# A change to a kernel

A Trainium2 kernel in raw Bass. Each change is traced through the code before it is run; then its result is given, and at the end why.

## The inputs

From the reference program:

~~~python
D_MODEL = 1024
BATCH = 1
SEQ = 256
DEPTH = 2
GRID_W = 64
CTX_LEN = 256
EPS = 1e-6
N_MOD = 6
MLA_HEADS = 4
Q_LORA = 256
KV_LORA = 128
QK_NOPE = 64
QK_ROPE = 32
V_HEAD = 64
MLA_WIDTH = MLA_HEADS * V_HEAD
MLA_SCALE = (QK_NOPE + QK_ROPE) ** -0.5
ROPE_THETA = 10000.0
Q_BLOCK = 128
SC_WIDTH = 256
SC_KERNEL = 3
SSD_HEADS = 8
SSD_HEAD_DIM = 64
SSD_WIDTH = SSD_HEADS * SSD_HEAD_DIM
SSD_GROUPS = 2
SSD_STATE = 64
SSD_CONV = 3
SSD_CHUNK = 128
SSD_GN = SSD_GROUPS * SSD_STATE
SSD_XBC = SSD_WIDTH + 2 * SSD_GN
D_MIX = MLA_WIDTH + SC_WIDTH + SSD_WIDTH
IN_MLA = Q_LORA + KV_LORA + QK_ROPE
IN_SC = 3 * SC_WIDTH
IN_SSD = SSD_WIDTH + SSD_XBC + 2 * SSD_HEADS
D_IN = IN_MLA + IN_SC + IN_SSD
D_FF = 4 * D_MODEL
HEAD_DIM = 64
PLE_DIM = 256
BLOCK = 128
N_MIXERS = 3
LN_EPS = 1e-5
DEEPNORM_ALPHA = (2 * DEPTH) ** 0.25
DEEPNORM_BETA = (8 * DEPTH) ** -0.25
A_GROUPS = ((128, 1), (512, 4), (2048, 16))
A_HEADS = D_MODEL // HEAD_DIM
A_WIDTH = A_HEADS * HEAD_DIM
def setup_inputs(seed=0):
    out = dict(first_inputs(seed))
    for name, value in second_inputs(seed + 1).items():
        if name != "x":
            out[name + "_2"] = value
    return out
def setup_inputs(seed=0):
    import zlib
    import numpy as np
    out = dict(_drawn_inputs(seed))
    spreads = {}
    factors = {'ctx': 4.209,
     'mla_q_norm': 8.0,
     'w_uq': 3.072,
     'mla_kv_norm': 8.0,
     'ssd_conv_b': 8.0,
     'ssd_d': 30.777,
     'b_sinks_2': 8.0,
     'ssd_a_log': 7.032,
     'ssd_dt_bias': 2.987,
     'ssd_norm': 3.229}
    for name, (base, spread) in spreads.items():
        noise = np.random.default_rng([zlib.crc32(name.encode()), seed]).standard_normal(out[name].shape)
        drawn = base * np.exp(spread * noise) if base else spread * noise
        out[name] = jnp.asarray(drawn.astype(out[name].dtype))
    for name, factor in factors.items():
        out[name] = (out[name] * factor).astype(out[name].dtype)
    return out
~~~

## The kernel

This version passes the check below. Parts that the changes do not touch are left out, as marked.

~~~python
import math
import numpy as np
import concourse.bass as bass
from concourse import mybir
F32 = mybir.dt.float32
F32R = mybir.dt.float32r
ALU = mybir.AluOpType
ACT = mybir.ActivationFunctionType
AX = mybir.AxisListType
P = 128
D = 1024
KC = D // P
SEQ = 256
# ... lines 14 to 34 left out
RAW_SLOTS, HALF_SLOTS = 3, 4
# ... lines 36 to 98 left out
    def tick(self, *keys):
        self.n += 1
        Signal.newest[0] = self
        for k in keys:
            self.mine[k] = self.n
        return self.sem, 1
    def at(self, key):
        return self.counts[key] if self.counts is not None else 1
# ... lines 107 to 109 left out
    def wait_ge(self, signal, value):
        if value > self.reached.get(signal.name, 0):
            self.reached[signal.name] = value
            self.engine.wait_ge(signal.sem, value)
class Unit:
    def __init__(self, kind, loads, n, key, id, blocks, x, t=None):
        self.kind, self.loads, self.n, self.key, self.id = kind, loads, n, key, id
# ... lines 117 to 120 left out
        self.sid = None
        self.by_k = key in [(0, 'kv'), (1, 'kv'), (0, 0, 0), (1, 0, 0)]
        self.alone = False
        self.bank = None
        self.halves = None
def build(nc, A, out, counts):
# ... lines 127 to 139 left out
    s_cos2 = signal("cos2")
# ... lines 141 to 227 left out
    s_rope2 = signal("rope2")
    s_rs = signal("rs")
    s_s2 = signal("s2")
    s_sc = signal("sc")
    s_sg = signal("sg")
    s_sh2 = signal("sh2")
    s_sin2 = signal("sin2")
# ... lines 235 to 275 left out
    def at(name, shape, offset, dt=F32):
        return nc.alloc_sbuf_tensor_at(name, shape, dt, offset=offset).ap()
# ... lines 278 to 300 left out
    rope = place("rope_sb", [P, 2, SEQ])
# ... lines 302 to 376 left out
    SH, RR, YA, AP_, AZ, AQ, AK, AV = [SH0, SH1], [RR0, RR1], [YA0, YA1], [AP0, AP1], [AZ0, AZ1], [AQ0, AQ1], [AK0, AK1], [AV0, AV1]
    banks = [nc.alloc_psum_tensor(f"bank{i}", [P, 512], F32).ap() for i in range(4)]
    wide = nc.alloc_psum_tensor("bank45", [P, 1024], F32).ap()
    banks += [wide[:, 0:512], wide[:, 512:1024]]
    wide_odd = nc.alloc_psum_tensor("bank67", [P, 1024], F32).ap()
# ... lines 382 to 392 left out
    units, steps = [], []
    def fm(w, rows, col, n, blocks, kind, key, x, t, between=None, more=()):
        cols = [(col, n), *more]
        n = sum(m for _, m in cols)
        loads, at_ = [], 0
        for c, m in cols:
            loads.append((0, 8 * n, at_, m, w[rows:rows + D, c:c + m].rearrange("(k p) n -> p k n", p=P)))
            at_ += m
        u = Unit(kind, loads, n, key, len(units), blocks, x, t)
        units.append(u)
        unit_steps(u, between)
    opened = []
# ... lines 405 to 427 left out
    two = [(0, P), (P, P)]
# ... lines 429 to 437 left out
    def lone_mod(l, m, bank=None):
        u = without_step(mod_units, l, m, m + 1)
        u.alone, u.bank = True, bank
        return u
    def w_in_units(l, opening):
# ... lines 443 to 446 left out
        fm(w, 0, COL_XBC + 512, 256, two, "win", (l, "bc"), x, [ALL] * 2)
        fm(w, 0, COL_XBC, 256, two, "win", (l, "xs0"), x, [ALL] * 2)
        steps.append(("mla_square", l))
        fm(w, 0, COL_XBC + 256, 256, two, "win", (l, "xs1"), x, [ALL] * 2)
        steps.append(("mla_norm", l))
        fm(w, 0, COL_GC, 256, two, "win", (l, "gc"), x, [t1] * 2)
        fm(w, 0, COL_VAL, 256, two, "win", (l, "val"), x, [t1] * 2)
# ... lines 454 to 456 left out
        fm(w, 0, COL_GB, 256, two, "win", (l, "gb"), x, [t1] * 2)
        fm(w, 0, COL_Z, 256, two, "win", (l, "z0"), x, [t1] * 2)
        steps.append(("ssd_cs", l))
        steps.append(("short_conv", l))
        fm(w, 0, COL_Z + 256, 256, two, "win", (l, "z1"), x, [t1] * 2)
# ... lines 462 to 480 left out
    steps.append(("split_hi", 1))
    steps.append(("mod_mm", m[2]))
    steps.append(("norm", 0, "mix", (0, 1), 1))
    steps.append(("split_to", 3))
# ... lines 485 to 508 left out
    for u in (u_kv, u_q):
        u.first_half_done = None
        u.halves = (3, 4)
        steps.append(("unit", u))
    fill = [(0, i) for i in range(8, 24)] + [(1, i) for i in range(0, 24)]
    def gap_units(first, second):
        u0 = without_step(*first)
# ... lines 516 to 519 left out
        u0.halves, u1.halves = (3, 4), (3, 4)
# ... lines 521 to 549 left out
    for l in range(LAYERS):
# ... lines 551 to 580 left out
        for i in range(4):
            fm(A["w_out"][l], 0, 256 * i, 256, two, "wout", (l, i), ("y", l), [t1] * 2)
            filler(40 if i == 0 else 0, (l, 20))
        steps.append(("mod_flush",))
        def ff1_unit(g, i):
            fm(A["w_ff1"][l], 0, g * D + 256 * i, 256, two, "ff1", (l, g, i), ("h", l, "ffn"), [t1] * 2)
# ... lines 587 to 593 left out
        steps.append(("mod_fuse", l, "g2"))
        for g in range(4):
            for i in range(2 if g == 0 else 0, 4):
                ff1_unit(g, i)
            for i in range(4):
                fm(A["w_ff2"][l], g * D, 256 * i, 256, two, "ff2", (l, g, i), ("f", l, g), [t1] * 2)
                filler(1, (l + 1, 8))
        steps.append(("mod_flush",))
        u0, u1, made = gap_units((kv_unit, 1), (q_unit, 1)) if l == 0 else (None, None, [])
        gap_post(l, "ffn", made)
    seq2 = [(0, SEQ)] * 2
    steps.append(("split2", 0))
    aw = A["a_w_in_2"][0]
# ... lines 607 to 631 stand in the diff
            for hq in range(4):
                us = [(3 * g * D + off + 256 * hq, "a" + what, g) for g in range(3) for what, off in (("q", 0), ("k", D))]
# ... lines 634 to 653 stand in the diff
        proj_unit(i, 1)
        steps.append(("ln", i))
        for j in range(4):
            fm(A["ple_w_gate_2"][i], 0, 256 * j, 256, two, "gate", (i, j), ("g2", i), seq2)
    steps.append(("out",))
    slot_due = [0] * RAW_SLOTS
    for u in units:
        slot_due[u.id % RAW_SLOTS] += 16 * len(u.loads)
        u.raw_due = slot_due[u.id % RAW_SLOTS]
    split_units = [u for u in units if u.kind != "mod"]
    for n, u in enumerate(split_units):
        u.sid = n
    for u in units:
        u.halves_next = 2 * sum(v.id <= u.id + 1 for v in split_units) - 1
        u.halves_ahead = u.halves_next + sum(v.id == u.id + 2 for v in split_units)
        if u.halves is not None:
            u.halves_next, u.halves_ahead = (2 * u.sid + n for n in u.halves)
    N_HALF = 2 * len(split_units)
    mods = [u.key for u in units if u.kind == "mod"]
    mod_no = {key: n for n, key in enumerate(mods)}
    last_win = {u.key[0]: u.id for u in units if u.kind == "win"}
    mla_last = {l: (l, MLA_HEADS - 1, 1) for l in range(LAYERS)}
    mod_step = {st[1].key: n for n, st in enumerate(steps) if st[0] in ("unit", "mod_mm") and st[1].kind == "mod"}
    def half_size(u):
        return 2 * u.n if u.kind == "proj" else 4 * u.n
    def segs(t):
        return [(s, slice(SEQ * s, SEQ * s + SEQ)) for s in (0, 1) if t[0] <= SEQ * s < t[1]]
# ... lines 681 to 686 left out
    def bc(ap, shape):
        return ap.broadcast_to(shape)
# ... lines 689 to 692 left out
    def parts(kind, l, which=None):
# ... lines 694 to 703 left out
    def both(b):
        return b.rearrange("p (b t) -> p b t", b=2)
    def x_parts(u):
        kind = u.x[0]
        if kind in ("h", "y", "f"):
# ... lines 709 to 712 left out
    def att_p(ip, e):
        i, p = ip
        if ip == (0, PAIRS - 1):
# ... lines 716 to 727 left out
    def _(engine):
        sp = Waits(engine)
        def load(dst, src, s):
            nc.sync.dma_start(dst, src).then_inc(s, 16)
        load(ident, A["k_ident"], vec_in)
        for name, (r, m) in VEC2.items():
            src = {"c": A["c"][0], "c_ctx": A["c_ctx"]}.get(name)
# ... lines 735 to 740 left out
        def rope_tables():
            load(rope, A["k_rope"], rope_in)
            load(axial, A["k_axial"], rope_in)
        def constant_tables():
            for name, dst in (("tri", tri), ("tri_neg", tri_neg), ("last", last)):
                load(dst, A["k_" + name], consts_in)
            load(sel[0:48], A["k_sel"], consts_in)
            for l in range(LAYERS):
                nc.sync.dma_start(dt_bias[:, l, :], A["ssd_dt_bias"][l].rearrange("a b -> (a b)").partition_broadcast(P)).then_inc(consts_in, 16)
                nc.sync.dma_start(a_log[:, l, :], A["ssd_a_log"][l].rearrange("a b -> (a b)").partition_broadcast(P)).then_inc(consts_in, 16)
                for odd in (0, 1):
                    with nc.allow_non_contiguous_dma(reason="eight values per layer"):
                        nc.sync.dma_start(d_skip[64 * odd:64 * odd + 64, l, :],
                                            A["ssd_d"][l].rearrange("(j two) -> two j", two=2)[odd].partition_broadcast(64)).then_inc(consts_in, 16)
# ... lines 755 to 758 left out
        for u in units:
            if u.key == (0, "bc"):
# ... lines 761 to 764 left out
            if u.id >= RAW_SLOTS:
                before = units[u.id - RAW_SLOTS]
                if before.kind == "mod":
                    sp.wait_ge(s_gemm, s_gemm.at(("blk", before.id, 0)))
                else:
                    sp.wait_ge(s_lo_ready, s_lo_ready.at(2 * before.sid + 1))
            for off, width, c, m, src in u.loads:
                dst = raw[u.id % RAW_SLOTS][:, off:off + width].rearrange("p (k n) -> p k n", n=u.n)
                with nc.allow_non_contiguous_dma(reason="sixteen columns of step sizes"):
                    load(dst[:, :, c:c + m], src, raw_in[u.id % RAW_SLOTS])
            if u.kind == "win" and u.key == (1, "kv"):
# ... lines 776 to 788 left out
    def _(engine):
# ... lines 790 to 801 left out
        def block_readers(u, bi):
            if u.key[1:] == ("kv",) and bi == 1:
# ... lines 804 to 806 left out
            if u.kind in ("aq", "ak"):
                return ((s_cos2, u.key + (u.kind,)),)
            if u.kind == "bkv":
                return ((s_cos2, u.key + ("kb",)),) if bi == 0 else ((s_vb2, bi - 1),)
            if u.kind == "gate" or u.kind == "ff1" and u.packed:
                return ((s_sg if u.kind == "gate" else s_relu, u.key),)
            signal = {"wout": s_y_copy, "ff1": s_relu, "ff2": s_f_add, "av": s_v2, "az": s_z2, "gate": s_sg, "out2": s_v32}[u.kind]
# ... lines 814 to 833 left out
        def unit(u, halves=(0, 1), only=None):
# ... lines 835 to 853 left out
            if u.kind == "proj":
                (xh, xl), t_at = x_parts(u)
                for half in halves:
                    s = (2 * u.sid + half) % HALF_SLOTS
                    pe.wait_ge(s_lo_ready, s_lo_ready.at(2 * u.sid + half))
# ... lines 859 to 864 left out
                    ins.then_inc(*s_gemm.tick(("blk", u.id, half), ("half", 2 * u.sid + half)))
# ... lines 866 to 868 left out
            for half in halves:
                s = (2 * u.sid + half) % HALF_SLOTS
                pe.wait_ge(s_lo_ready, s_lo_ready.at(2 * u.sid + half))
# ... lines 872 to 876 left out
                for bi, kk in turns:
# ... lines 878 to 880 left out
                    if half == 0 and kk == 0:
                        if u.packed and bi == 0:
                            both = next_bank((u.id, 0), *block_readers(u, 0), *block_readers(u, 1))
# ... lines 884 to 897 left out
                    first, final = k == 0 and not (u.packed and bi == 1), k == KC - 1
# ... lines 899 to 944 left out
        def mla_norm(l):
# ... lines 946 to 949 left out
            nc.tensor.matmul(b[:, 0:T], ones, RSM[:, 0, :], start=True, stop=True).then_inc(*s_mla_sum.tick(("mla", l, "kv")))
# ... lines 951 to 954 left out
        def mla_proj(l):
# ... lines 956 to 964 left out
            pe.wait_ge(s_mla_n, s_mla_n.at((l, "kv")))
# ... lines 966 to 1003 left out
        def ssd_dt(l):
            pe.wait_ge(s_u_out, s_u_out.at((l, "kv", "dt")))
# ... lines 1006 to 1110 left out
        def att2_scores(ip, part):
# ... lines 1112 to 1115 left out
            if i == 0 and part == 0:
                dst = [acquire(3 + 3 * e, (s_mx2, (ip, part, e))) for e in (0, 1)]
            elif i == 0:
                for b in range(4, 8):
                    acquire(b, (s_mx2, (ip, part, b // 6)))
                dst = [wide, wide_odd]
            elif part == 0:
                dst = [acquire(3 + 3 * e, (s_mx2, (ip, 1, e))) for e in (0, 1)]
            else:
                dst = [banks[3][:, P:], banks[6][:, P:]]
            n = P if part == 0 else SEQ
            for g in range(G):
                pe.wait_ge(s_rope2, s_rope2.at((i, p // 2, g, "aq", blk)))
                pe.wait_ge(s_rope2, s_rope2.at((i, p // 2, g, "ak", blk) if i == 0 else (1, 0, "kb", 0)))
# ... lines 1130 to 1135 left out
            ins.then_inc(*s_s2.tick((ip, part)))
        def att2_turn(ip):
# ... lines 1138 to 1140 left out
            dst = []
# ... lines 1142 to 1161 left out
        def att2_pv(ip):
# ... lines 1163 to 1208 left out
        for st in steps:
# ... lines 1210 to 1277 left out
    def _(engine):
# ... lines 1279 to 1299 left out
        def bank(u, bi):
            act.wait_ge(s_gemm, s_gemm.at(("blk", u.id, bi)))
            return banks[bank_of[(u.id, bi)]]
# ... lines 1303 to 1317 left out
        sh_turn = [0]
        def unit(u):
# ... lines 1320 to 1328 left out
            elif kind == "win":
# ... lines 1330 to 1340 left out
                for bi, (c0, m) in enumerate(u.blocks):
# ... lines 1342 to 1351 left out
                    elif part in ("q", "gc", "gb"):
                        dst = {"q": QC, "gc": GC, "gb": GB}[part]
                        f(dst[:, bi, t[0]:t[1]], ps, ACT.Copy).then_inc(*key(u.key + (bi,)))
# ... lines 1355 to 1374 left out
            elif kind == "ff1" and u.packed:
# ... lines 1376 to 1383 left out
                f(FX[:, 2 * i:2 * i + 2, :], both(R32[i % 2]), ACT.Square).then_inc(*s_fh.tick((l, g, 2 * i), (l, g, 2 * i + 1)))
# ... lines 1385 to 1407 left out
            elif kind in ("aq", "ak") or kind == "bkv":
# ... lines 1409 to 1411 left out
                if sh_turn[0] >= 2:
                    act.wait_ge(s_rope2, s_rope2.at(("n", sh_turn[0] - 2)))
# ... lines 1414 to 1416 left out
                ins.then_inc(*s_sh2.tick(key))
# ... lines 1418 to 1426 left out
            elif kind == "av":
                i, hq, g = u.key
                if hq >= 2:
                    act.wait_ge(s_o2, s_o2.at((i, 2 * (hq - 2) + 1)))
                f(AV[hq % 2][:, g, :, :], both(bank(u, 1)), ACT.Copy).then_inc(*s_v2.tick(u.key + (0,), u.key + (1,)))
            elif kind == "az":
                i, hq, g = u.key
                if hq >= 2:
                    act.wait_ge(s_ya, s_ya.at((i, 2 * (hq - 2) + 1)))
                f(AZ[hq % 2], both(bank(u, 1)), ACT.Silu).then_inc(*s_z2.tick(u.key + (0,), u.key + (1,)))
            elif kind == "proj":
                i, part = u.key
                for n in range(2):
# ... lines 1440 to 1442 left out
                    f(PJ[:, 2 * m:2 * m + 2, :], both(bank(u, n)), ACT.Copy).then_inc(*s_pj.tick((i, m)))
                splits(u.halves_ahead)
            elif kind == "gate":
# ... lines 1446 to 1448 left out
                f(SH[j % 2], both(bank(u, 1)), ACT.Sigmoid).then_inc(*s_sg.tick(u.key))
# ... lines 1450 to 1478 left out
        def half_root(summed, key, src, dst, eps):
            act.wait_ge(summed, summed.at(key))
            f(dst, src, ACT.Abs_reciprocal_sqrt, bias=eps_c[:, eps:eps + 1]).then_inc(*s_rs.tick(key))
# ... lines 1482 to 1657 left out
        def att2_turn(ip):
# ... lines 1659 to 1661 left out
            elif i == 1:
                act.wait_ge(s_o2, s_o2.at((0, PAIRS - 1)))
# ... lines 1664 to 1679 left out
        for st in steps:
            kind, args = st[0], st[1:]
# ... lines 1682 to 1692 left out
            elif kind in ("split_to", "split_hi"):
# ... lines 1694 to 1740 left out
            elif kind == "att2_first":
                att2_exp(*args, 0)
            elif kind == "att2_second":
                att2_exp(*args, 1)
            elif kind == "att2_turn":
                att2_turn(*args)
            elif kind == "att2_pv":
# ... lines 1748 to 1752 left out
            elif kind == "ln_sum":
                i = args[0]
                act.wait_ge(s_ln_total, s_ln_total.at((i, "mean")))
                f(SH[0][:, 0, :], banks[7][:, 0:SEQ], ACT.Copy, scale=1.0 / D).then_inc(*s_ln_stat.tick((i, "mean")))
# ... lines 1757 to 1759 left out
            elif kind == "ln":
                i = args[0]
                f(small[0:1, 60:61], small[0:1, 61:62], ACT.Abs_reciprocal_sqrt, bias=eps_c[0:1, 0:1])
                half_root(s_ln_total, ("ln", i), banks[7][:, 0:SEQ], SH[1][:, 0, :], 1)
# ... lines 1764 to 1775 left out
    def _(engine):
# ... lines 1777 to 1795 left out
            ins.then_inc(*s_dve_chain.tick(s_dve_chain.n))
            dve.wait_ge(*so_far())
        def bank(u, bi):
            dve.wait_ge(s_gemm, s_gemm.at(("blk", u.id, bi)))
            return banks[bank_of[(u.id, bi)]]
        def rest(dst, src, hi, ready):
            v.tensor_tensor(dst, src, hi.bitcast(F32), ALU.subtract).then_inc(*ready)
        def add_square(key, k, sl):
            dve.wait_ge(s_sq, s_sq.at(key + (k,)))
            if k == 0:
                ins = v.tensor_copy(ACC[:, sl], SQ[0][:, sl])
            else:
                dve.wait_ge(s_acc, s_acc.at(key + (k - 1,)))
                ins = v.tensor_tensor(ACC[:, sl], ACC[:, sl], SQ[k % 2][:, sl], ALU.add)
# ... lines 1810 to 1815 stand in the diff
            run_late()
            if u.kind != "proj":
                splits(u.halves_ahead)
            dve.wait_ge(*so_far())
            kind = u.kind
            if kind == "mod":
                n = mod_no[u.key]
                if n >= 2:
                    late.append(lambda: mod_flush(mods[n - 2]))
            elif kind == "win":
                l, part = u.key
                if part == "val" and u.packed:
                    b = bank(u, 1)
                    dve.wait_ge(s_u_out, s_u_out.at((l, "gc", 1)))
                    dve.wait_ge(s_pads, s_pads.at(l))
                    v.tensor_tensor(TP[:, :, 1, 1:257], both(b), GC[:, :, SEQ:T], ALU.mult).then_inc(*s_val.tick((l, "val", 0), (l, "val", 1)))
                elif part == "val":
                    for bi in (0, 1):
                        t = u.t[bi]
                        b = bank(u, bi)
# ... lines 1836 to 1841 left out
                elif part in ("bc", "xs0", "xs1"):
                    for bi in (0, 1):
                        j = 4 + bi if part == "bc" else 2 * int(part[2]) + bi
# ... lines 1845 to 1850 left out
            elif kind == "wout":
                l, i = u.key
                t = t_of(l)
                sl = slice(t[0], t[1])
                if u.packed:
                    v.tensor_copy(YM[:, 2 * i:2 * i + 2, sl], both(bank(u, 1))).then_inc(*s_y_copy.tick(u.key + (0,), u.key + (1,)))
                for bi in (0, 1):
                    m = 2 * i + bi
                    if not u.packed:
                        v.tensor_copy(YM[:, m, sl], bank(u, bi)[:, 0:t[1] - t[0]]).then_inc(*s_y_copy.tick(u.key + (bi,)))
                    if m < KC - 2:
                        late.append(lambda m=m: add_square(("p", l, "mix"), m, sl))
            elif kind == "ff1" and u.packed:
# ... lines 1864 to 1869 left out
                rest(FXL[:, 2 * i:2 * i + 2, :], both(FQ[i % 2]), FX[:, 2 * i:2 * i + 2, :], s_parts_f.tick(*keys))
            elif kind == "ff1":
                l, g, i = u.key
                t = t_of(l)
                sl = slice(t[0], t[1])
# ... lines 1875 to 1883 left out
            elif kind == "ff2":
                l, g, i = u.key
                t = t_of(l)
                sl = slice(t[0], t[1])
                for bi in (0, 1):
                    m = 2 * i + bi
                    if u.packed:
                        y, b, keys = YM[:, 2 * i:2 * i + 2, sl], both(bank(u, 1)), (u.key + (0,), u.key + (1,))
                    else:
                        y, b, keys = YM[:, m, sl], bank(u, bi)[:, 0:t[1] - t[0]], (u.key + (bi,),)
                    if bi == 0 or not u.packed:
                        if g == 0:
                            ins = v.tensor_copy(y, b)
                        else:
                            dve.wait_ge(s_f_add, s_f_add.at((l, g - 1, i, bi)))
                            ins = v.tensor_tensor(y, y, b, ALU.add)
                        ins.then_inc(*s_f_add.tick(*keys))
# ... lines 1901 to 1931 stand in the diff
                                       op0=ALU.mult, op1=ALU.add).then_inc(*s_v32.tick(u.key + (0,), u.key + (1,)))
                for bi in (0, 1):
                    m = 2 * j + bi
                    def add(i=i, m=m):
                        dve.wait_ge(s_v32, s_v32.at((i, m // 2, m % 2)))
                        total = RR[0][:, 0, :]
                        if m == 0:
                            ins = v.tensor_copy(total, V32[:, 0, :])
                        else:
                            dve.wait_ge(s_ln_acc, s_ln_acc.at((i, "mean", m - 1)))
                            ins = v.tensor_tensor(total, total, V32[:, m, :], ALU.add)
                        ins.then_inc(*s_ln_acc.tick((i, "mean", m), *([(i, "mean")] if m == KC - 1 else [])))
                    late.append(add)
            elif kind == "proj":
                splits(u.halves_ahead)
            elif kind == "gate":
                i, j = u.key
                m = slice(2 * j, 2 * j + 2)
# ... lines 1950 to 1952 left out
                v.tensor_tensor(RR[j % 2], SH[j % 2], PJ[:, m, :], ALU.mult).then_inc(*s_gmul.tick((i, j)))
                dve.wait_ge(s_gmul, s_gmul.at((i, j)))
                v.tensor_tensor(XT[:, m, SEQ:T], XT[:, m, SEQ:T], RR[j % 2], ALU.add).then_inc(*s_x2_new.tick((i, 2 * j), (i, 2 * j + 1)))
# ... lines 1956 to 1962 left out
        def conv(l, name, j, blocks, src, dst, signal, key, s0=0):
            dve.wait_ge(s_vt, s_vt.at(l))
            w = [vec(l, name, blocks * k + j) for k in range(3)]
            chain(v.tensor_scalar(dst, src[:, s0:2, 0:256], w[0], None, ALU.mult))
            chain(v.scalar_tensor_tensor(out=dst, in0=src[:, s0:2, 1:257], scalar=w[1], in1=dst, op0=ALU.mult, op1=ALU.add))
            ins = v.scalar_tensor_tensor(out=dst, in0=src[:, s0:2, 2:258], scalar=w[2], in1=dst, op0=ALU.mult, op1=ALU.add)
# ... lines 1969 to 1973 left out
        def mod_flush(key):
            if key in flushed:
                return
            flushed.add(key)
# ... lines 1978 to 1981 left out
        def mod_fuse(l, part):
# ... lines 1983 to 1986 left out
            chain(v.tensor_tensor(m, m, bc(vec(l, "b_mod", a, n).unsqueeze(2), [P, n, 2]), ALU.add))
            if part in ("mix", "ffn"):
                g = vec(l, "g_pre_mix" if part == "mix" else "g_pre_ffn", 0, KC)
                v.scalar_tensor_tensor(out=fA, in0=modT[l][:, a + KC:a + 2 * KC, :], scalar=1.0, in1=bc(g.unsqueeze(2), [P, KC, 2]),
                                       op0=ALU.add, op1=ALU.mult).then_inc(*s_fused.tick((l, part), *((l, part, j) for j in range(4))))
            else:
                g = vec(l, "g_post_mix" if part == "g1" else "g_post_ffn", 0, KC)
                v.tensor_tensor(fG, m, bc(g.unsqueeze(2), [P, KC, 2]), ALU.mult).then_inc(*s_fused.tick((l, part)))
        def fuse_pair(j):
# ... lines 1996 to 2000 left out
            chain(v.tensor_tensor(m, m, bc(b.unsqueeze(3), [P, 2, 2, 2]), ALU.add))
            v.scalar_tensor_tensor(out=fA[:, 2 * j:2 * j + 2, :], in0=modT[0][:, KC + 2 * j:KC + 2 * j + 2, :], scalar=1.0,
                                   in1=bc(vec(0, "g_pre_mix", 2 * j, 2).unsqueeze(2), [P, 2, 2]), op0=ALU.add, op1=ALU.mult)\
                .then_inc(*s_fused.tick((0, "mix", j)))
        def refine(key, src, h, tmp, eps):
            dve.wait_ge(s_rs, s_rs.at(key))
            chain(v.scalar_tensor_tensor(out=tmp, in0=h, scalar=-1.0, in1=h, op0=ALU.mult, op1=ALU.mult))
            chain(v.scalar_tensor_tensor(out=tmp, in0=src, scalar=4 * eps, in1=tmp, op0=ALU.add, op1=ALU.mult))
            v.scalar_tensor_tensor(out=h, in0=tmp, scalar=3.0, in1=h, op0=ALU.add, op1=ALU.mult).then_inc(*s_inv.tick(key))
        def norm_sum(l, which, u1=None):
            t = ALL if which == "mix" else t_of(l)
            sl = slice(t[0], t[1])
            if u1 is not None:
                splits(2 * u1.sid + 1)
            refine(("n", l, which), banks[7][:, 0:t[1] - t[0]], RS[:, sl], ACC[:, sl], EPS)
        def norm(l, which, some, upto=-1):
            t = ALL if which == "mix" else t_of(l)
            sl = slice(t[0], t[1])
            dve.wait_ge(s_inv, s_inv.at(("n", l, which)))
            a = 0 if which == "mix" else 3 * KC
            def low(a_, b_):
# ... lines 2022 to 2025 left out
                at_ = slice(sl.start - t0, sl.stop - t0)
# ... lines 2027 to 2029 left out
            for n, (a_, b_) in enumerate(groups):
# ... lines 2031 to 2033 left out
                v.tensor_tensor(x, XT[:, a_:b_, sl], bc(RS[:, sl].unsqueeze(1), [P, b_ - a_, sl.stop - sl.start]), ALU.mult)\
                    .then_inc(*s_xn.tick(*((l, "n", which, k) for k in range(a_, b_))))
                if t != ALL:
                    dve.wait_ge(s_xn, s_xn.at((l, "n", which, a_)))
                    dve.wait_ge(s_fused, s_fused.at((l, which, a_ // 2)))
                    for k in range(a_, b_):
                        ins = v.tensor_scalar(H32[k // 2 % 2][:, k % 2, sl], XN[k // 2 % 2][:, k % 2, sl], fA[:, k, 0:1], modT[l][:, a + k, 0:1],
                                              ALU.mult, ALU.add)
# ... lines 2042 to 2050 left out
        def post(l, which):
            run_late()
            t = t_of(l)
            sl = slice(t[0], t[1])
            refine(("p", l, which), banks[7][:, 0:t[1] - t[0]], RS[:, sl], ACC[:, sl], EPS)
            dve.wait_ge(s_inv, s_inv.at(("p", l, which)))
            for a_, b_ in ((0, 2), (2, 4), (4, 6), (6, 7), (7, 8)):
                dve.wait_ge(s_yg, s_yg.at((l, which, b_ - 1)))
                x = XN[a_ // 2 % 2][:, a_ % 2:a_ % 2 + b_ - a_, sl]
                chain(v.tensor_tensor(x, YM[:, a_:b_, sl], bc(RS[:, sl].unsqueeze(1), [P, b_ - a_, sl.stop - sl.start]), ALU.mult))
                v.tensor_tensor(XT[:, a_:b_, sl], XT[:, a_:b_, sl], x, ALU.add).then_inc(*s_x_new.tick(*((l, which, k) for k in range(a_, b_))))
# ... lines 2062 to 2064 left out
        def mla_norm(l):
            t = t_of(l)
            sl = slice(t[0], t[1])
            dve.wait_ge(s_u_out, s_u_out.at((l, "kv", 1)))
# ... lines 2069 to 2071 left out
            refine(("mla", l, "kv"), banks[3][:, 0:T], RSM[:, 1, :], TMP0, EPS)
            dve.wait_ge(s_inv, s_inv.at(("mla", l, "kv")))
            v.scalar_tensor_tensor(out=CK, in0=CK, scalar=vec(l, "mla_kv_norm"), in1=RSM[:, 1, :], op0=ALU.mult, op1=ALU.mult)\
                .then_inc(*s_mla_n.tick((l, "kv")))
# ... lines 2076 to 2081 left out
        def rotate(a, tmp, n):
            cos = bc(axial[64:96, 0:1, :], [32, n, SEQ])
            sin = bc(axial[64:96, 1:2, :], [32, n, SEQ])
# ... lines 2085 to 2087 left out
            chain(v.tensor_tensor(tmp, tmp, sin, ALU.mult))
            chain(v.tensor_tensor(a, a, cos, ALU.mult))
            chain(v.tensor_tensor(a, a, tmp, ALU.add))
# ... lines 2091 to 2124 left out
        def ssd_dt(l):
            dve.wait_ge(s_ssd_a, s_ssd_a.at((l, "dt")))
            ps = banks[5][:, 0:64].rearrange("p (c h) -> p c h", c=4)
            v.tensor_tensor(XR, ps, bc(dt_bias[:, l:l + 1, :], [P, 4, 16]), ALU.add).then_inc(*s_xr.tick(l))
# ... lines 2129 to 2161 left out
        def ssd_g(l):
# ... lines 2163 to 2165 left out
            for c, d in XW:
                v.tensor_tensor(XW[c, d].rearrange("p (h f) -> p h f", h=8), XTK[:, c, 0:512].rearrange("p (h f) -> p h f", h=8),
                                bc(WW[:, c, 8 * d:8 * d + 8].unsqueeze(2), [P, 8, 64]), ALU.mult).then_inc(*s_xw.tick((l, c, d)))
# ... lines 2169 to 2176 left out
        def ssd_rec(l):
            dve.wait_ge(s_dec, s_dec.at(l))
            dve.wait_ge(s_sin0, s_sin0.at(l))
            r = slice(0, 64)
            for a, b in ((1, 2), (2, 3)):
                dve.wait_ge(s_st, s_st.at((l, a)))
                chain(v.tensor_tensor(Sin[r, b, :].rearrange("p (h d) -> p h d", h=8), Sin[r, a, :].rearrange("p (h d) -> p h d", h=8),
                                      bc(DEC[r, a, :].unsqueeze(2), [64, 8, 64]), ALU.mult))
                ins = v.tensor_tensor(Sin[r, b, :], Sin[r, b, :], ST[r, a, :], ALU.add)
# ... lines 2186 to 2189 left out
        def ssd_head(l, h):
            cc = range(CHUNKS) if l == 0 else range(2, 4)
            t0 = cc[0] * P
            if 0 < h <= SSD_HEADS:
# ... lines 2194 to 2200 left out
                chain(v.tensor_tensor(m[:, t0:T].rearrange("p (c t) -> p c t", t=P), EE[0][g % 2][:, t0:T].rearrange("p (c t) -> p c t", t=P),
                                      bc(DT[:, cc[0]:CHUNKS, g:g + 1], [P, len(cc), P]), ALU.mult))
                dve.wait_ge(s_ee, s_ee.at((l, g, 1)))
                for c in cc:
                    ins = v.scalar_tensor_tensor(out=m[:, c * P:(c + 1) * P], in0=EE[1][g % 2][:, c * P:(c + 1) * P],
                                                 scalar=DT[:, c, 8 + g:9 + g], in1=m[:, c * P:(c + 1) * P], op0=ALU.mult, op1=ALU.add)
                ins.then_inc(*s_ssd_m.tick((l, g)))
            p = pair_of(h)
            if p is not None:
                dve.wait_ge(s_ssd_y, s_ssd_y.at((l, p)))
                v.scalar_tensor_tensor(out=YM[:, 4 + p, t0:T], in0=XC[:, p, t0:T], scalar=d_skip[:, l, p:p + 1],
                                       in1=banks[5 if p % 2 else 7][:, 0:T - t0], op0=ALU.mult, op1=ALU.add).then_inc(*s_ssd_ys.tick((l, p)))
# ... lines 2213 to 2224 left out
        def y_lo(l, k):
            t = t_of(l)
            sl = slice(t[0], t[1])
# ... lines 2228 to 2239 left out
        def att2_max(ip, part):
# ... lines 2241 to 2246 left out
            dve.wait_ge(s_s2, s_s2.at((ip, part if i == 0 else 1)))
            if part == 0 and p >= (1 if i == 0 else 6) and ip != (0, PAIRS - 1):
                dve.wait_ge(s_t2, s_t2.at(((i, p - 1), 2, 0) if i == 0 else ((i, p - 6), 0, 1)))
            for e in (0, 1):
# ... lines 2251 to 2255 left out
                v.tensor_tensor_reduce(out=att_p(ip, e)[:, a:a + n], in0=src[:, 0:n], in1=mask[:, a:a + n], scale=1.0, scalar=-3e38,
                                       op0=ALU.add, op1=ALU.max, accum_out=small[:, c:c + 1]).then_inc(*s_mx2.tick((ip, part, e)))
# ... lines 2258 to 2263 left out
            elif part == 1:
                for e in (0, 1):
                    cc = slice(c + 2 * e, c + 2 * e + 2)
# ... lines 2267 to 2272 left out
                v.tensor_tensor(small[:, sink:sink + 4].rearrange("p (e t) -> p e t", t=2), small[:, neg:neg + 4].rearrange("p (e t) -> p e t", t=2),
                                bc(sinks[:, 2 * p:2 * p + 2].unsqueeze(2), [P, 2, 2]), ALU.add).then_inc(*s_sk2.tick(ip))
            if part == 1:
                late.append(lambda: att2_scale(ip))
        def att2_scale(ip):
# ... lines 2278 to 2281 left out
            if i == 1:
                chain(v.tensor_tensor(small[:, total:total + 4], small[:, total:total + 4], small[:, sink:sink + 4], ALU.add))
            chain(v.reciprocal(small[:, inv:inv + 4], small[:, total:total + 4]))
            for e in (0, 1):
                p_ = att_p(ip, e)
                for part, (a, n) in enumerate(((0, G * P), (G * P, G * SEQ))):
# ... lines 2288 to 2306 left out
        for at_step, st in enumerate(steps):
            kind, args = st[0], st[1:]
            dve.wait_ge(*so_far())
            if kind == "unit":
                unit(args[0])
            elif kind == "silu_c":
                v.memset(cs, 0.0).then_inc(*s_cs_zero.tick(0))
                engine.wait_ge(vec_in, 16 * (1 + len(VEC2)))
                v.tensor_reduce(pick, ident.rearrange("p (q j) -> p j q", q=4)[:, 0:2, :], AX.X, ALU.add).then_inc(*s_pick.tick(0))
            elif kind == "mod_flush":
                for key in mods:
                    if at_step > mod_step[key] and key not in flushed:
                        mod_flush(key)
            elif kind == "mod_fuse":
                mod_fuse(*args)
            elif kind == "mod_col":
# ... lines 2323 to 2328 stand in the diff
                if args[1] == KC:
                    norm_sum(0, "mix")
            elif kind == "fuse_pair":
                fuse_pair(*args)
            elif kind == "consts":
                engine.wait_ge(consts_in, 16 * CONSTS)
                v.tensor_scalar(sinks8, sinks, 1.0 / SCALE, None, ALU.mult).then_inc(*s_sinks8.tick(0))
            elif kind == "norm":
                norm(*args)
            elif kind == "post":
                post(*args)
            elif kind == "mla_norm":
                run_late()
# ... lines 2342 to 2365 left out
            elif kind == "att2_first":
                att2_max(*args, 0)
            elif kind == "att2_second":
                att2_max(*args, 1)
            elif kind == "att2_turn":
                run_late()
            elif kind == "att2_pv":
# ... lines 2373 to 2378 left out
            elif kind == "ln_sum":
# ... lines 2380 to 2382 left out
                for k in range(KC):
                    v.tensor_tensor(V32[:, k, :], V32[:, k, :], SH[0][:, 0, :], ALU.subtract).then_inc(*s_ln_d.tick((i, k)))
            elif kind == "ln":
                i = args[0]
                refine(("ln", i), banks[7][:, 0:SEQ], SH[1][:, 0, :], RR[1][:, 0, :], LN_EPS)
                dve.wait_ge(s_inv, s_inv.at(("ln", i)))
                hi, lo = parts2("g2", i)
                for k in range(KC + 1):
                    if k < KC:
                        v.scalar_tensor_tensor(out=V32[:, k, :], in0=V32[:, k, :], scalar=vec2(f"ln_g{i}", k), in1=SH[1][:, 0, :],
                                               op0=ALU.mult, op1=ALU.mult).then_inc(*s_ln_v.tick((i, k)))
                    if k > 0:
                        dve.wait_ge(s_ln_v, s_ln_v.at((i, k - 1)))
                        dve.wait_ge(s_g2_hi, s_g2_hi.at((i, k - 1)))
                        v.scalar_tensor_tensor(out=lo[:, k - 1, :], in0=V32[:, k - 1, :], scalar=vec2(f"ln_b{i}", k - 1),
                                               in1=hi[:, k - 1, :].bitcast(F32), op0=ALU.add, op1=ALU.subtract)\
                            .then_inc(*s_parts_g2.tick((i, k - 1)))
    @ctx_block.gpsimd
    def _(engine):
# ... lines 2402 to 2415 left out
        for st in steps:
            kind, args = st[0], st[1:]
# ... lines 2418 to 2427 left out
            elif kind == "ssd_rec":
# ... lines 2429 to 2431 left out
                r = slice(64, 128)
                for a, b in ((0, 3), (3, 2)):
                    pool.wait_ge(*so_far())
                    nc.gpsimd.tensor_tensor(Sin[r, b, :].rearrange("p (h d) -> p h d", h=8), Sin[r, a, :].rearrange("p (h d) -> p h d", h=8),
                                            bc(DEC[r, a, :].unsqueeze(2), [64, 8, 64]), ALU.mult).then_inc(*s_rec_back.tick((l, "decayed", a)))
                    pool.wait_ge(s_rec_back, s_rec_back.at((l, "decayed", a)))
                    pool.wait_ge(s_st, s_st.at((l, a)))
                    nc.gpsimd.tensor_tensor(Sin[r, b, :], Sin[r, b, :], ST[r, a, :], ALU.add)\
# ... lines 2440 to 2466 left out
def kernel(**inputs):
# ... lines 2468 to 2472 left out
    def program(counts):
        nc = _bacc.Bacc("TRN2", target_bir_lowering=False, num_devices=1)
        arrays, A = {}, {}
        for name in _INS:
            a = _np.ascontiguousarray(inputs[name])
            arrays[f"in_{name}_dram"] = a
            A[name] = nc.dram_tensor(f"in_{name}_dram", a.shape, _mybir.dt.from_np(a.dtype), kind="ExternalInput").ap()
        for name, a in tables.items():
            arrays[f"k_{name}_dram"] = a
            A["k_" + name] = nc.dram_tensor(f"k_{name}_dram", a.shape, _mybir.dt.from_np(a.dtype), kind="ExternalInput").ap()
# ... lines 2483 to 2488 left out
~~~

## The check

Each version is built for the chip and then run in the instruction-level simulator with its race detector on. The run must end, and the outputs must be finite and agree with the reference within bounds. A version can fail by a data race, a semaphore race, a deadlock, NaN or inf, wrong values, a read of memory that it has not written, or a refusal by the build. The simulator fills memory that was never written with NaN and refuses most reads of bytes that still belong to an earlier tile.

## Change 1, to the kernel above

~~~diff
--- before.py
+++ after.py
@@ -607,25 +607,39 @@
     PAIRS = HEADS // 2
     a_slots = {}
     for p, at_units in enumerate(((7, 8, 11, 12), (12, 13, 16, 17), (17, 18, 21, 22), (22, 23, 26, 27),
-                                  (27, 28, 31, 32), (32, 33, 35, 36), (36, 37, 39, 40), (38, 40, 41, 41))):
+                                  (27, 28, 31, 32), (32, 33, 35, 36), (36.5, 37, 39, 40), (38, 40, 41, 41))):
         for kind, n in zip(("att2_first", "att2_second", "att2_turn", "att2_pv"), at_units):
             a_slots.setdefault(n, []).append((kind, (0, p)))
-    def a_step(n):
-        for kind in ("att2_turn", "att2_pv", "att2_first", "att2_second"):
-            for st in a_slots.get(n, []):
+    def next_sid():
+        return sum(u.kind != "mod" for u in units)
+    def a_step(n, kinds=("att2_turn", "split_hi", "att2_pv", "att2_first", "att2_second")):
+        here = a_slots.get(n, [])
+        for kind in kinds:
+            if kind == "split_hi" and here:
+                steps.append((kind, 2 * next_sid() + 3))
+            for st in here:
                 if st[0] == kind:
                     steps.append(st)
-    def a_tail():
-        a_step(41)
-    B_SCORES, B_TURN, B_PV = 6, 10, 12
+    def a_tail(first):
+        steps.append(("split_hi", 2 * first.sid + 4))
+        a_step(41, ("att2_turn",))
+        steps.append(("split_to", 2 * first.sid + 4))
+        a_step(41, ("att2_pv",))
+    def opened_three():
+        pass
+    b_slots = {}
+    for p, at_halves in enumerate(((5, 8, 10), (6, 9, 11), (8, 11, 14), (9, 12, 15), (10, 13, 16), (11, 14, 17), (13, 16, 18), (14, 17, 19))):
+        for kinds, n in zip((("att2_first", "att2_second"), ("att2_turn",), ("att2_pv",)), at_halves):
+            for kind in kinds:
+                b_slots.setdefault(n, []).append((kind, (1, p)))
     def b_step(n):
-        if 0 <= n - B_PV < PAIRS:
-            steps.append(("att2_pv", (1, n - B_PV)))
-        if 0 <= n - B_TURN < PAIRS:
-            steps.append(("att2_turn", (1, n - B_TURN)))
-        if 0 <= n - B_SCORES < PAIRS:
-            steps.append(("att2_first", (1, n - B_SCORES)))
-            steps.append(("att2_second", (1, n - B_SCORES)))
+        for kind in ("att2_pv", "att2_turn", "att2_first", "att2_second"):
+            for st in b_slots.get(n, []):
+                if st[0] == kind:
+                    steps.append(st)
+    def b_between(n):
+        steps.append(("split_hi", 2 * next_sid() + 2))
+        b_step(n)
     for i in range(LAYERS):
         x = ("x2", i)
         if i == 0:
@@ -634,20 +648,27 @@
                 us += [(9 * D + 256 * hq, "az", 0)] + [(3 * g * D + 2 * D + 256 * hq, "av", g) for g in range(3)]
                 for n, (col, kind, g) in enumerate(us):
                     a_step(10 * hq + n)
-                    fm(aw, 0, col, 256, two, kind, (i, hq, g), x, seq2)
+                    fm(aw, 0, col, 256, two, kind, (i, hq, g), x, seq2,
+                       (lambda: a_step(36.5, ("att2_first",))) if 10 * hq + n == 36 else None)
             a_step(40)
         else:
             src = A["b_w_in_2"][0]
             fm(src, 0, D, 256, [(0, P), (P, P)], "bkv", (i, 0), x, seq2)
-            for n, (kind, hq) in enumerate([("aq", hq) for hq in range(4)] + [("az", hq) for hq in range(4)], 1):
+            for n, (kind, hq) in enumerate([(kind, hq) for kind, hqs in (("aq", (0, 1, 2)), ("az", (0,)), ("aq", (3,)), ("az", (1, 2, 3))) for hq in hqs], 1):
                 fm(src, 0, 256 * hq + (D + 256 if kind == "az" else 0), 256, two, kind, (i, hq, 0), x, seq2,
-                   (lambda n=n: b_step(2 * n + 1)) if 2 * n + 1 > B_SCORES else None)
+                   lambda n=n: b_between(2 * n + 1))
+                units[-1].halves = (4, 4)
                 b_step(2 * n + 2)
+                if kind == "aq":
+                    steps.append(("rope", units[-1]))
         for j in range(4):
             fm(A["a_w_out_2" if i == 0 else "b_w_out_2"][0], 0, 256 * j, 256, two, "out2", (i, j), ("y2", i), seq2,
-               ("open", a_tail if i == 0 else "open", None, None)[j])
+               ("open", "open", opened_three, None)[j])
             if i == 1 and j == 0:
                 b_step(19)
+            if i == 0 and j == 1:
+                opened[0].sid = next_sid() - 2
+                a_tail(opened[0])
         steps.append(("p_split", i))
         steps.append(("ln_sum", i))
         proj_unit(i, 0)
@@ -1810,6 +1831,33 @@
             ins.then_inc(*s_acc.tick(key + (k,)))
         xp_turn = [0]
         sh_turn = [0]
+        def rope_unit(u):
+            kind = u.kind
+            n = sh_turn[0]
+            m = 2 if kind != "bkv" else 1
+            b = both(bank(u, m - 1))[:, 0:m, :]
+            key = u.key + ((kind,) if kind != "bkv" else ("kb",))
+            i, hq, g = (1, 0, 0) if kind == "bkv" else u.key
+            cos, sin = (bc(rope[:, w:w + 1, :], [P, m, SEQ]) for w in (0, 1))
+            sh, rr = SH[n % 2][:, 0:m, :], RR[n % 2][:, 0:m, :]
+            dve.wait_ge(s_sh2, s_sh2.at(key))
+            v.tensor_tensor(rr, b, cos, ALU.mult).then_inc(*s_cos2.tick(key))
+            v.tensor_tensor(sh, sh, sin, ALU.mult).then_inc(*s_sin2.tick(n))
+            dve.wait_ge(s_cos2, s_cos2.at(key))
+            dve.wait_ge(s_sin2, s_sin2.at(n))
+            if kind != "bkv":
+                if hq >= 2 and i == 0:
+                    dve.wait_ge(s_s2, s_s2.at(((i, 2 * (hq - 2) + 1), 1)))
+                dst = (AQ if kind == "aq" else AK)[hq % 2]
+                v.tensor_tensor(dst[:, g if i == 0 else hq // 2, :, :], rr, sh, ALU.add)\
+                    .then_inc(*s_rope2.tick(key + (0,), key + (1,), ("n", n)))
+            else:
+                for kv in (0, 1):
+                    for dup in (0, 1):
+                        r, o = slice(64 * kv, 64 * kv + 64), slice(64 * dup, 64 * dup + 64)
+                        ins = v.tensor_tensor(AK[0][o, 0, kv, :], rr[r, 0, :], sh[r, 0, :], ALU.add)
+                ins.then_inc(*s_rope2.tick(key + (0,), ("n", n)))
+            sh_turn[0] += 1
         def unit(u):
             splits(u.halves_next)
             dve.wait_ge(*so_far())
@@ -1901,31 +1949,8 @@
                     if g == 3 and m < KC - 2:
                         late.append(lambda m=m: add_square(("p", l, "ffn"), m, sl))
             elif kind in ("aq", "ak", "bkv"):
-                n = sh_turn[0]
-                m = 2 if kind != "bkv" else 1
-                b = both(bank(u, m - 1))[:, 0:m, :]
-                key = u.key + ((kind,) if kind != "bkv" else ("kb",))
-                i, hq, g = (1, 0, 0) if kind == "bkv" else u.key
-                cos, sin = (bc(rope[:, w:w + 1, :], [P, m, SEQ]) for w in (0, 1))
-                sh, rr = SH[n % 2][:, 0:m, :], RR[n % 2][:, 0:m, :]
-                dve.wait_ge(s_sh2, s_sh2.at(key))
-                v.tensor_tensor(rr, b, cos, ALU.mult).then_inc(*s_cos2.tick(key))
-                v.tensor_tensor(sh, sh, sin, ALU.mult).then_inc(*s_sin2.tick(n))
-                dve.wait_ge(s_cos2, s_cos2.at(key))
-                dve.wait_ge(s_sin2, s_sin2.at(n))
-                if kind != "bkv":
-                    if hq >= 2 and i == 0:
-                        dve.wait_ge(s_s2, s_s2.at(((i, 2 * (hq - 2) + 1), 1)))
-                    dst = (AQ if kind == "aq" else AK)[hq % 2]
-                    v.tensor_tensor(dst[:, g if i == 0 else hq // 2, :, :], rr, sh, ALU.add)\
-                        .then_inc(*s_rope2.tick(key + (0,), key + (1,), ("n", n)))
-                else:
-                    for kv in (0, 1):
-                        for dup in (0, 1):
-                            r, o = slice(64 * kv, 64 * kv + 64), slice(64 * dup, 64 * dup + 64)
-                            ins = v.tensor_tensor(AK[0][o, 0, kv, :], rr[r, 0, :], sh[r, 0, :], ALU.add)
-                    ins.then_inc(*s_rope2.tick(key + (0,), ("n", n)))
-                sh_turn[0] += 1
+                if kind != "aq" or u.key[0] == 0:
+                    rope_unit(u)
             elif kind == "out2":
                 i, j = u.key
                 v.scalar_tensor_tensor(out=V32[:, 2 * j:2 * j + 2, :], in0=XT[:, 2 * j:2 * j + 2, SEQ:T], scalar=ALPHA, in1=both(bank(u, 1)),
@@ -2323,6 +2348,8 @@
                 mod_flush(args[0].key)
             elif kind == "split_to":
                 splits(args[0])
+            elif kind == "rope":
+                rope_unit(*args)
             elif kind == "norm_sum":
                 norm_sum(*args)
             elif kind == "sum_part":
~~~

### Trace

1. Hunks in order.
 - The layer-0 slot table moves `att2_first` of pair 6 from 36 to 36.5.
 - `a_step` gains `split_hi` steps. `a_tail` becomes split_hi, turn, split_to, pv. `opened_three` is new, with body `pass`.
 - `b_slots` replaces `B_SCORES/B_TURN/B_PV`, and `b_between` adds a `split_hi`.
 - Unit 36 gets a between function. Layer-1 order becomes aq0, aq1, aq2, az0, aq3, az1, az2, az3, with halves (4, 4) and a separate `rope` step after each aq.
 - out2 becomes open, open, `opened_three`, None, and layer 0 presets `opened[0].sid`.
 - The rotary code moves to `rope_unit` on VectorE. It touches SH, RR, AQ, AK, s_cos2, s_sin2 and s_rope2.

2. Is `rope_unit` the same code? The moved lines match the removed ones: it waits s_sh2, ticks s_cos2 and s_sin2, waits for both, then adds into AQ or AK and ticks s_rope2. Its operands are one PSUM input with one SBUF input, or two SBUF inputs, as before. Nothing is lost in the move.

3. Could scores run ahead of the rope? PE waits `s_rope2.at((i, p // 2, g, "aq", blk))`. Unit n has its between at 2n+1 and its after-step at 2n+2, followed by the rope.
 - Pair 0 scores at 5, and aq0 (n=1) was roped after 4.
 - Pair 2 is at 8, and aq1 (n=2) was roped after 6.
 - Pair 4 is at 10, and aq2 (n=3) was roped after 8.
 - Pair 6 is at 13, and aq3 (n=5) was roped after 12.
 No score asks for a later rope.

4. Does the delay let SH be overwritten? ACT waits `s_rope2.at(("n", sh_turn[0] - 2))` before its third and later writes. VectorE's own counter increases in the same aq order, bkv first. The turns agree: bkv 24, then aq 25 to 28. For PSUM, the next user of an aq bank waits on s_cos2 through `block_readers`. A score in b_step(2n+2) comes before the rope on VectorE, so it would cycle only if scores took the unit's bank. Printed scores take banks 3 to 7, while the unit rotation is in lines left out. No fault is shown here.

5. att_p reuse in layer 1: pair 6 (13) waits for `((i, p - 6), 0, 1)`, the turn of pair 0 at 8. Pair 7 (14) waits for pair 1's at 9. Both are earlier in the lists.

6. Transposed tiles awaiting pv: the turns are at 8, 9, 11, 12, 13, 14, 16, 17 and the pvs at 10, 11, 14, 15, 16, 17, 18, 19. After step 13, pairs 2, 3 and 4 are turned and none of them is consumed. Formerly two were outstanding (turn at 10+p, pv at 12+p, pv first). The wait that fixes the slot count lies just before `elif i == 1: act.wait_ge(s_o2, ...)`, which is left out. With two slots, turn 4 would wait for pv 2, which is issued later. With three slots it is fine. This stays open.

7. Ring of halves. `HALF_SLOTS` is 4, so half h reuses the slot of h-4. The default `halves_next` is 2·sid+3 and `halves_ahead` is 2·sid+4; both are read here as exclusive bounds, though the body of `splits` is in lines left out. On that reading, halves (4, 4) produce up to 2·sid+3 at unit start. On that reading the slot belonged to half 2·sid-1 of the previous unit, already issued on PE, so nothing is waited for too early.

8. `a_step`'s split_hi, on the same reading: with next unit s, the bound 2s+3 adds half 2s+2, whose slot was that of 2s-2, the first half of unit s-1, already issued. The 36.5 call passes only `("att2_first",)`, so the count that includes unit 36 is not used there. Pair 6 needs hq 3's aq and ak, units 30 to 35, all roped by then.

9. Layer-0 tail. Let out2 j0 have sid s. The preset `next_sid() - 2` after j0 and j1 gives s, which is right, so no `None` enters the arithmetic. Opening j0 uses half 2s, and opening j1 uses half 2s+2. On that reading unit 39 leaves lo ready up to 2s+1. PE waits in j1's opening for lo of 2s+2. On that reading ACT makes its hi in a_step(40) (bound 2s+3). VectorE reaches `split_to 2s+4` after `run_late()`, whose att2_scale depends on ACT exps already fed by scores at 40. VectorE does not wait on PE's turn there. So j1 opens, the turn follows, then pv.

10. j2 now has a callable instead of None. In the printed uses (`b_between`, `a_step(36.5)`, old `a_tail`), a callable runs between the two halves of its own unit. What `unit_steps` does with the `opened` list is in lines left out. The name `opened_three` and the change from None say that j2's first half is issued while j0 and j1 are still open.

11. Follow PE under that order: j2's first half is half 2(s+2) = 2s+4, and `pe.wait_ge(s_lo_ready, s_lo_ready.at(2 * u.sid + half))` needs its lo. Who writes it? Layer 0's `split_to` stops at bound 2s+4, i.e. half 2s+3 if the bound is exclusive. `opened_three` adds no split step. The next VectorE step is unit(j0): `splits(u.halves_next)` reaches bound 2s+3 and `splits(u.halves_ahead)` reaches 2s+4. On that reading half 2s+4 is still missing. Then `both(bank(u, 1))` waits for s_gemm `("blk", j0, 1)`.

12. PE issues j0's closing half only after j2's opening, in its single instruction stream, and on that reading that opening is stuck on lo of 2s+4. On that reading VectorE would make 2s+4 only in unit(j1) (`halves_next` = 2(s+1)+3 = 2s+5), after unit(j0). PE would wait for VectorE and VectorE for PE. The slot itself is free, since half 2s has been multiplied, so on that reading only the missing split to bound 2s+5 holds things up.

13. Layer 1: az3 ends at bound 2s+2. On the exclusive reading, j1's half 2s+2 is supplied at unit(j0)'s start by bound 2s+3, which would explain why two open units worked. On that reading a third one would again need 2s+4 and meet the same stop.

14. Could the alternative hold, with the opened units closed before j2's first half? Then `pass` would be harmless. The hidden lines could do that, but the function would have no visible purpose.

15. Weighing: the moved rope, the SH turns, the sid preset and the tail's split order hold. The first expected failure is the circular wait at layer 0's third out2 unit, on the missing half 2s+4. The three outstanding turns in layer 1 are a second possible stop. Both rest partly on lines left out. The forecast is a hang.

Verdict before the run: it deadlocks (chance of passing: 27 in 100).

### Result

The version passed the check. It also gave the right result on a Trainium2 chip.

## Why change 1 passed

A near version deadlocked:

~~~text
DeadlockException: Deadlock detected!
simulate(): machine quiescent with 7 timeline(s) still parked — deadlock:
  Core 0: DVE waits for ACT, ACT waits for DVE.
  Core 0: DVE is stuck at I-17756 (TensorTensor, kernel.py:2325): z2 (Sem238) is 4 and must be >= 5. ACT I-14216 (Activation, kernel.py:1457) would add 1, but comes 31 instructions after I-14170, where ACT is stuck; 3 more instructions would add to it.
  Core 0: ACT is stuck at I-14170 (Activation, kernel.py:1699): ya (Sem236) is 8 and must be >= 9. DVE I-17756 (TensorTensor, kernel.py:2325) would add 1, but DVE is stuck at it; 7 more instructions would add to it.
[cut]
~~~

From that version to this one:

~~~diff
--- before.py
+++ after.py
@@ -629,5 +629,5 @@
         pass
     b_slots = {}
-    for p, at_halves in enumerate(((5, 8, 9), (6, 9, 10), (8, 11, 12), (9, 12, 13), (10, 13, 14), (12, 15, 16), (13, 16, 17), (14, 17, 18))):
+    for p, at_halves in enumerate(((5, 8, 10), (6, 9, 11), (8, 11, 14), (9, 12, 15), (10, 13, 16), (11, 14, 17), (13, 16, 18), (14, 17, 19))):
         for kinds, n in zip((("att2_first", "att2_second"), ("att2_turn",), ("att2_pv",)), at_halves):
             for kind in kinds:
@@ -655,5 +655,5 @@
             src = A["b_w_in_2"][0]
             fm(src, 0, D, 256, [(0, P), (P, P)], "bkv", (i, 0), x, seq2)
-            for n, (kind, hq) in enumerate([("aq", hq) for hq in range(4)] + [("az", hq) for hq in range(4)], 1):
+            for n, (kind, hq) in enumerate([(kind, hq) for kind, hqs in (("aq", (0, 1, 2)), ("az", (0,)), ("aq", (3,)), ("az", (1, 2, 3))) for hq in hqs], 1):
                 fm(src, 0, 256 * hq + (D + 256 if kind == "az" else 0), 256, two, kind, (i, hq, 0), x, seq2,
                    lambda n=n: b_between(2 * n + 1))
~~~

The near version broke at layer 1's gate. The message has VectorE needing `z2` at 5. Layer 0's four "az" units give 4, so the fifth tick is layer 1's az0, from `s_z2.tick(u.key + (0,), u.key + (1,))`. ScalarE needs `ya` at 9. Layer 0's eight pairs give 8, so the ninth is layer 1's pair 0, ticked by the stuck VectorE instruction, likely its gating in "att2_pv".

In the near version az0 was unit n=5 (slots 11 and 12), but pair 0's pv stood at 9. ScalarE runs in list order, so it waited for `ya` before reaching az0, while VectorE waited for az0.

The passing version needs both edits. az0 becomes n=4, whose after-step is 10, and pv 0 moves to 10. The others match: az1 is n=6 and pv 2 is at 14; az2 is n=7 and pv 4 is at 16; az3 is n=8 and pv 6 is at 18. The reverse wait also holds: az2 waits for pair 1 (pv at 11), az3 for pair 3 (pv at 15).

The rule comes from the code and the message: the producer's step must precede, on its in-order engine, any step that waits on the consumer. Either edit alone is not run.

The trace in hindsight. Steps 7 to 9 and 11 to 13 went wrong in the split bounds. They took these bounds as exclusive, so that layer 0's `split_to` 2s+4 would stop at half 2s+3, and built the circular wait on half 2s+4 from that. No printed line gives this reading: `splits` runs `while split_at[0] <= min(upto, N_HALF - 1)`, an inclusive bound, so `split_to` 2s+4 makes half 2s+4 itself and the stop is not met. Step 14 dismissed the alternative because the function would have no visible purpose; `unit_steps` does put j2's first half before the closing of j0 and j1, though a name is not evidence.

The split counts of steps 7 to 9 and 11 are each one half short. Step 6 recounts correctly (pairs 2, 3 and 4 outstanding after 13), and the stop it left open is not met in this version either.

No step compared the "az" order with the pv slots, though step 1 listed the order and step 6 the slots. The printed `at_halves`, the comprehension over `kind, hqs` and `fm(..., lambda n=n: b_between(2 * n + 1))` followed by `b_step(2 * n + 2)` show that pv 0, 2, 4 and 6 each fall in the after-step of their own az unit, with no slack.

To carry over. When a change reorders projection units and attention slots together, list for each pair the slot of every unit it consumes, the gate as well as the query, against the slot of the step that uses it. Do not take a split bound as exclusive before reading its loop, and do not infer an issue order from a function's name.
